# A change to a kernel

A Trainium2 kernel in Tile. Each change is traced through the code before it is run; then its result is given, and at the end why.

## The inputs

From the reference program:

~~~python
D_MODEL = 1024
BATCH = 1
SEQ = 1024
DEPTH = 1
CHUNK = 64
MEM_LEN = 256
EPS = 1e-6
CONV_W = 4
GDN_HEADS = 4
GDN_DK = 128
GDN_DV = 128
GDN_QK = GDN_HEADS * GDN_DK
GDN_VD = GDN_HEADS * GDN_DV
LRU_DIM = D_MODEL // 2
LRU_BLOCKS = 8
LRU_BW = LRU_DIM // LRU_BLOCKS
LRU_C = 8.0
MIX_DIM = GDN_VD + LRU_DIM
IN_SPLITS = (3 * GDN_QK, GDN_VD, GDN_HEADS, GDN_HEADS, LRU_DIM, LRU_DIM)
IN_COLS = 3 * GDN_QK + GDN_VD + 2 * GDN_HEADS + 2 * LRU_DIM
XA_HEADS = 4
XA_DH = D_MODEL // XA_HEADS
PEER_HEADS = 8
PEER_NKEYS = 128
PEER_N = PEER_NKEYS * PEER_NKEYS
PEER_DQ = 256
PEER_DH = PEER_DQ // 2
PEER_TOPK = 16
PEER_BLOCK = 128
kernel_name = 'hybrid_gdn_rglru_peer_block'
~~~

The reference program's inputs, by name, type and shape:

~~~text
x: float32 [1, 1024, 1024]
mem: float32 [1, 256, 1024]
norm_mix_w: float32 [1, 1024]
w_in: float32 [1, 1024, 3080]
conv_qkv_w: float32 [1, 4, 1536]
gdn_a_log: float32 [1, 4]
gdn_dt_bias: float32 [1, 4]
gdn_norm_w: float32 [1, 128]
lru_conv_w: float32 [1, 4, 512]
lru_conv_b: float32 [1, 512]
lru_wa: float32 [1, 8, 64, 64]
lru_ba: float32 [1, 512]
lru_wx: float32 [1, 8, 64, 64]
lru_bx: float32 [1, 512]
lru_lambda: float32 [1, 512]
w_out: float32 [1, 1024, 1024]
norm_xattn_w: float32 [1, 1024]
norm_mem_w: float32 [1, 1024]
xattn_wq: float32 [1, 1024, 1024]
xattn_wkv: float32 [1, 1024, 2048]
xattn_wo: float32 [1, 1024, 1024]
norm_ffn_w: float32 [1, 1024]
peer_wq: float32 [1, 1024, 2048]
peer_subkeys: float32 [1, 8, 2, 128, 128]
peer_u: float32 [1, 16384, 1024]
peer_v: float32 [1, 16384, 1024]
norm_final_w: float32 [1024]
~~~

## The kernel

This version passes the check below. Parts that the changes do not touch are left out, as marked.

~~~python
from contextlib import ExitStack
from math import prod
import concourse.bass as bass
import concourse.tile as tile
from concourse import mybir
from concourse._compat import with_exitstack
F = mybir.dt.float32
BF = mybir.dt.bfloat16
FR = mybir.dt.float32r
I32 = mybir.dt.int32
U32 = mybir.dt.uint32
AF = mybir.ActivationFunctionType
OP = mybir.AluOpType
AX = mybir.AxisListType
D = 1024
S = 1024
T = 256
NB = T // 128
NP = S // T
D0 = T
TD = 2 * T
EC = 8
NC = 128 // EC
NCH = D // 128
H = 4
EPS = 1e-6
MEM = 256
PH = 8
TK = 16
NCAND = 80
BIG = 3.0e38
NROW = 6
RANK = (1, 1, 1, 0)
HOP, SLACK, WAIT = 100.0, 8000.0, 1000.0
SHARE = (6.0, 1.0, 6.0, 1.0)
L_NORM, L_STEP, L_CONV, L_SOFT, L_GATE = 14000.0, 2500.0, 4000.0, 6000.0, 1500.0
PACES = (2800.0, 2800.0, 2800.0, 3500.0)
PACE_G, DENSE = 3500.0, 1316000.0
FIRST = 0
EARLY = T
UNITS = ((0, 1), (128, 1), (256, 2), (512, 2), (768, 2))
CB = 2
LATE = 3
@with_exitstack
def block_kernel(ctx: ExitStack, tc: tile.TileContext, a):
    nc = tc.nc
    pool = nc.gpsimd
    dma = [0.0]
    written = {}
    def part(x):
        lo = x.offset
        return lo, lo + sum(st * (n - 1) for st, n in list(x.ap)[1:])
    def known(x):
        lo, hi = part(x)
        return max([t for (l, h), t in written.get(x.tensor.name, {}).items() if l <= hi and h >= lo],
                   default=0.0)
    def wrote(x, t):
        written.setdefault(x.tensor.name, {})[part(x)] = t
    def moved(n):
        dma[0] = max(dma[0], pe.at) + n / 360.0
        return dma[0] + 2000.0
    class Engine:
        def __init__(self, engine, fixed, rate):
            self.engine, self.fixed, self.rate = engine, fixed, rate
            self.at = self.total = self.end = 0.0
            self.log = []
        def __getattr__(self, op):
            call = getattr(self.engine, op)
            def f(*args, **kw):
                r = call(*args, **kw)
                aps = [x for x in list(args) + list(kw.values()) if isinstance(x, bass.AP)]
                if op == "dma_start":
                    moved(prod(args[0].shape) * 4)
                else:
                    self.spend(aps)
                    self.log.append((r.ins, self.at))
                return r
            return f
        def spend(self, aps, n=0):
            t0 = max([self.at] + [known(x) for x in aps[1:]])
            ns = self.fixed + self.rate * (n or max(prod(x.shape[1:]) for x in aps))
            self.at = t0 + ns
            self.end = max(self.end, self.at)
            self.total += ns
            wrote(aps[0], self.at + HOP)
    class Paced(Engine):
        def __init__(self):
            super().__init__(nc.tensor, 0.0, 0.0)
            self.ns, self.pace, self.real = 0.0, PACES[0], True
        def matmul(self, out, l, r, **kw):
            self.engine.matmul(out, l, r, **kw)
            self.rate = 1.67 if r.dtype == F else 0.42
            self.tick([out, l, r])
        def transpose(self, out, i, ident):
            self.engine.transpose(out, i, ident)
            self.rate = 0.43
            self.tick([out, i])
        def tick(self, aps):
            t = self.at, self.total
            self.spend(aps, prod(aps[-1].shape[1:]))
            self.ns += self.at - t[0] if self.real else self.total - t[1]
            while self.ns > self.pace and (not self.real or dve.at < self.at + SLACK and not late_row()):
                self.ns -= self.pace
                step()
# ... lines 105 to 107 left out
    consts = ctx.enter_context(tc.tile_pool(name="consts", bufs=1))
    small = ctx.enter_context(tc.tile_pool(name="small", bufs=2))
    gat = ctx.enter_context(tc.tile_pool(name="gat", bufs=1))
    early = gat.tile([128, NROW + 2, D], FR, name="rb")
    place = []
    selp = ctx.enter_context(tc.tile_pool(name="sel", bufs=1))
    front, fps = ExitStack(), ExitStack()
    fc = front.enter_context(tc.tile_pool(name="fc", bufs=1))
    psum = fps.enter_context(tc.tile_pool(name="psum", bufs=1, space=bass.MemoryType.PSUM))
    def bank(tag, bufs=2):
        return psum.tile([128, 512], F, name=tag, bufs=bufs)
    identf = consts.tile([128, 128], F, name="identf")
    identb = fc.tile([128, 128], BF, name="identb")
    triu = fc.tile([128, 128], F, name="triu")
    ones = fc.tile([128, 128], F, name="ones")
    negm = fc.tile([128, 128], BF, name="negm")
    iota16 = consts.tile([128, 16], BF, name="iota16")
    wmask = [fc.tile([128, 128], BF, name=f"wm{lv}") for lv in range(7)]
    mix = ExitStack()
    fp = mix.enter_context(tc.tile_pool(name="mix", bufs=1, side="right"))
    qkv = fp.tile([128, 12, T], F, name="qkv")
# ... lines 129 to 131 left out
    st = [fp.tile([128, 4, 128], F, name=n, bufs=2) for n in ("Y", "Xi")]
    jp, pi, pj, rs = [st[0][:, i, :].bitcast(I32) for i in range(4)]
    pool.iota(jp, pattern=[[1, 128]], base=0, channel_multiplier=-1)
    dve.tensor_scalar(identf, jp, 0.0, None, op0=OP.is_equal)
    def masks():
        cs, (m1, rsf, csf) = st[1][:, 0, :].bitcast(I32), [st[1][:, i, :] for i in (1, 2, 3)]
        dve.tensor_scalar(identb, jp, 0.0, None, op0=OP.is_equal)
        dve.tensor_scalar(triu, jp, 0.0, None, op0=OP.is_ge)
        dve.memset(ones, 1.0)
        dve.tensor_scalar(negm, jp, 0.0, -1.0e30, op0=OP.is_lt, op1=OP.mult)
        pool.iota(iota16, pattern=[[1, 16]], base=0, channel_multiplier=0,
                  allow_small_or_imprecise_dtypes=True)
        pool.iota(pi, pattern=[[0, 128]], base=0, channel_multiplier=1)
        pool.iota(pj, pattern=[[1, 128]], base=0, channel_multiplier=0)
        for lv in range(7):
            r, c = (pj, pi) if lv == 0 else (pi, pj)
            dve.tensor_scalar(rs, r, lv, None, op0=OP.logical_shift_right)
            dve.tensor_scalar(cs, c, lv, None, op0=OP.logical_shift_right)
# ... lines 150 to 153 left out
            dve.tensor_copy(rsf, rs)
            dve.scalar_tensor_tensor(m1, m1, 1.0, rsf, op0=OP.is_equal, op1=OP.mult)
            dve.tensor_sub(wmask[lv], identf, m1)
    def to_all(src, n):
        return bass.AP(tensor=src.tensor, offset=src.offset, ap=[[0, 128], [1, n]])
    def bcast_row(src, n, name, p=fc):
        t = p.tile([128, n], F, name=name)
        pool.dma_start(t, to_all(src, n))
        return t
    def ld(name, shape, queue=pool):
        t = fc.tile(list(shape), F, name="c_" + name)
        queue.dma_start(t, a[name])
        return t
# ... lines 167 to 174 left out
    wabh, wabl = [fc.tile([128, 8, 8], FR, name="wab" + n) for n in "hl"]
# ... lines 176 to 181 left out
    def rsqrt(v, n, name):
        ti = small.tile([128, n], I32, name=name + "i")
        y = small.tile([128, n], F, name=name + "y")
        t = small.tile([128, n], F, name=name + "t")
        dve.tensor_scalar(ti, v.bitcast(I32), 1, None, op0=OP.logical_shift_right)
        dve.tensor_scalar(y.bitcast(I32), ti, -1.0, 1597463007.0, op0=OP.mult, op1=OP.add)
        for _ in range(3):
            dve.tensor_mul(t, y, y)
            dve.scalar_tensor_tensor(t, t, -0.5, v, op0=OP.mult, op1=OP.mult)
            dve.scalar_tensor_tensor(y, t, 1.5, y, op0=OP.add, op1=OP.mult)
        return y
    def softplus(x, n, name):
        e = small.tile([128, n], F, name=name + "e")
        d = small.tile([128, n], F, name=name + "d")
        z2 = small.tile([128, n], F, name=name + "z")
# ... lines 197 to 209 left out
    def c8(t):
        return t.rearrange("p (c m) -> p c m", c=8)
    x2d = tc.dram_tile([S, D], F, name="x2d")
    hTd = tc.dram_tile([128, 8, TD], F, name="hTd")
    gd = tc.dram_tile([NC, 128, TD, EC], F, name="gd")
    def wload(src):
        w = wp.tile([128, D], F, name="w", bufs=3)
        sp.dma_start(w, src)
        return c8(w)
    def norm(X, nb, Y, junk):
        ss = small.tile([128, nb], F, name="n_ss")
        for b in range(nb):
            act.activation(junk, X[b], AF.Square, accum_out=ss[:, b:b + 1])
        dve.tensor_scalar(ss, ss, 1.0 / D, EPS, op0=OP.mult, op1=OP.add)
        rstd = rsqrt(ss, nb, "n_")
        for b in range(nb):
            act.activation(Y[b], X[b], AF.Copy, scale=rstd[:, b:b + 1])
        return rstd
    class Both:
        def __init__(self, *t):
            self.t = t
        def __getitem__(self, i):
            return self.t[i[1] // 4][:, i[1] % 4, i[2]]
    class Pair:
        def __init__(self, hi, lo, tmp):
            self.hi, self.lo, self.tmp = hi.bitcast(FR), lo.bitcast(FR), tmp
    def low(i):
        return early[:, 2 * i:2 * i + 2, :].rearrange("p s (c t) -> p (s c) t", c=D // T)
    def transposed(hT, Y, nb, wcol):
        for c in range(8):
            if c:
                yield 0
            pt = bank("tp", 2)
            for b in range(nb):
                pe.transpose(pt[:, b * 128:(b + 1) * 128], Y[b][:, c * 128:(c + 1) * 128], identf)
            hi = hT.hi if isinstance(hT, Pair) else hT
            act.activation(hi[:, c, :], pt[:, :nb * 128], AF.Copy, scale=wcol[:, c:c + 1])
            if hi is not hT:
                dve.scalar_tensor_tensor(hT.lo[:, c, :], pt[:, :nb * 128], wcol[:, c:c + 1],
                                         hi[:, c, :].bitcast(F), op0=OP.mult, op1=OP.subtract)
    def norm_T(p, X, nb, wcol, Y, pair=None):
        hT = p.tile([128, 8, T], F, name="hT", bufs=1)
        junk = hT[:, 0:D // T, :].rearrange("p c t -> p (c t)")
        rstd = norm(X, nb, Y, junk.bitcast(FR) if pair else junk)
        yield list(Y)
        hT = hT[:, :, :nb * 128]
        if pair:
            hT = Pair(hT, *pair)
        yield from transposed(hT, Y, nb, wcol)
        return hT, rstd
    nhi = [0]
    def mm3(out, l, r, start, stop):
        pe.matmul(out, l[0], r[0], start=start, stop=False)
        pe.matmul(out, l[0], r[1], start=False, stop=False)
        pe.matmul(out, l[1], r[0], start=False, stop=stop)
    def proj_T(wname, j, hT, n):
        if isinstance(hT, Pair):
            nhi[0] += 1
            w = wload(a[wname][j])
            hi, lo = [c8(early[:, 4 + 2 * (nhi[0] % 2) + k, :]) for k in range(2)]
            act.copy(hi, w)
            dve.tensor_sub(lo, w, hi.bitcast(F))
            ps = bank("pj")
            for c in range(8):
                mm3(ps[:, :n], (hi[:, c, :], lo[:, c, :]), (hT.hi[:, c, :], hT.lo[:, c, :]), c == 0, c == 7)
        else:
            w = wload(a[wname][j])
            ps = bank("pj")
# ... lines 278 to 281 left out
    def proj(wname, j, lhs, nb, b0=0):
        if isinstance(lhs, Pair):
            ps = yield from proj_T(wname, j, lhs, nb * 128)
            t = lhs.tmp()
            act.copy(t, ps[:, :nb * 128])
            yield [t]
            ps = bank("tp", 2)[:, :nb * 128].rearrange("p (b m) -> p b m", b=nb)
# ... lines 289 to 293 left out
        ps = bank("pj").rearrange("p (b m) -> p b m", b=4)[:, 0:nb, :]
# ... lines 295 to 299 left out
    ealog = fc.tile([128, 4], F, name="ealog")
    sp2 = fc.tile([128, 4], F, name="sp2")
    nsp4 = fc.tile([128, 4], F, name="nsp4")
    hba = fc.tile([128, 2, 4], F, name="hba")
    hcw = fc.tile([128, 12, 4], F, name="hcw")
    def constants():
        masks()
        act.activation(ealog, alog, AF.Exp)
        nlam = small.tile([128, 4], F, name="nlam")
        dve.tensor_scalar(nlam, lpar[:, 3, :], -1.0, None, op0=OP.mult)
        spl = softplus(nlam, 4, "sp4")
        dve.tensor_scalar(sp2, spl, 2.0, None, op0=OP.mult)
        dve.tensor_scalar(nsp4, spl, -4.0, None, op0=OP.mult)
        dve.tensor_scalar(hba, lpar[:, 1:3, :], 0.5, None, op0=OP.mult)
        dve.tensor_scalar(gnw, gnw, 0.5, None, op0=OP.mult)
        dve.tensor_scalar(hcw, convw, 0.5, None, op0=OP.mult)
    def memory(p, KT, VM):
        M = []
        buf = p.tile([128, 8, T], F, name="oT", bufs=1)
# ... lines 319 to 322 left out
        mT, _ = yield from norm_T(p, M, 2, wmemc, M, pair=(low(1), lambda: p.tile([128, T], F, name="pqT", bufs=2)))
        for j in range(8):
            ps = yield from proj_T("wk", j, mT, MEM)
            act.copy(KT[:, j, :], ps[:, :MEM])
        for j in range(8):
            ps = yield from proj("wv", j, mT, 2)
            act.copy(VM[:, :, j * 128:(j + 1) * 128], ps)
    state = [fc.tile([128, 4, 128], F, name=f"St{i}") for i in range(2)]
    def B4(t):
        return t[:, :, None].to_broadcast([128, 4, 128])
    def M4(m):
        return m[:, None, :].to_broadcast([128, 4, 128])
    def b4(tag="gd", bufs=2):
        return bank(tag, bufs).rearrange("p (h d) -> p h d", h=4)
    def load_x(qkv, t0):
        for b, t in enumerate(blocks_of(qkv[:, 4:12, :])):
            sp.dma_start(t, a["x"][t0 + b * 128:t0 + (b + 1) * 128, :])
    def norm_x(fp, qkv):
        X = blocks_of(qkv[:, 4:12, :])
        junk = fp.tile([128, NB, 4, 128], F, name="zs", bufs=1)
        norm(X, NB, X, junk.rearrange("p a b c -> p (a b c)"))
    class Pass:
        def __init__(self, t0):
            self.t0, self.ready, self.x1 = t0, set(), []
        def finished(self):
            return self.t0 in done and (self.t0 > 0 or 128 in done)
    def heads(fp, P, prev, qkv):
        t0, ready = P.t0, P.ready
        def conv(ps, ti, w, out, bias=0.0):
            buf = fp.tile([128, T + 3], F, name="cbuf", bufs=CB)
            dve.tensor_copy(buf[:, 0:3], hist[:, ti, :])
            act.copy(buf[:, 3:3 + T], ps[:, :T])
            dve.tensor_copy(hist[:, ti, :], buf[:, T:T + 3])
            act.activation(out, ps[:, :T], AF.Identity, scale=w[:, 3:4], bias=bias)
            for j in range(3):
                dve.scalar_tensor_tensor(out, buf[:, j:j + T], w[:, j:j + 1], out, op0=OP.mult, op1=OP.add)
        def tmp():
            return fp.tile([128, T], F, name="cy", bufs=CB)
# ... lines 361 to 363 left out
        hT = fp.tile([128, 8, T], F, name="hT", bufs=1)
        if prev:
            X = blocks_of(qkv[:, 4:12, :])
# ... lines 367 to 371 left out
        ps = bank("pj", 2)
        for c in range(8):
            if t0 < EARLY:
                mm3(ps[:8, :T], (wabh[:, c, :], wabl[:, c, :]), (hT.hi[:, c, :], hT.lo[:, c, :]), c == 0, c == 7)
            else:
                pe.matmul(ps[:8, :T], wab[:, c, :], hT[:, c, :], start=c == 0, stop=c == 7)
        abT = fp.tile([128, T], F, name="cth", bufs=1)[:8, :]
        act.copy(abT, ps[:8, :T])
        pt = bank("tp", 2)
        for b in range(NB):
            pe.transpose(pt[:, b * 8:(b + 1) * 8], abT[:, b * 128:(b + 1) * 128], identf[:8, :8])
        ab = small.tile([128, NB, 8], F, name="ab")
        act.copy(ab, pt[:, :NB * 8])
        if t0 == 0:
            constants()
        xg = small.tile([128, NB, 4], F, name="xg")
        dve.tensor_add(xg, ab[:, :, 0:4], dtb[:, None, :].to_broadcast([128, NB, 4]))
        spg = softplus(xg.rearrange("p a b -> p (a b)"), NB * 4, "spg").rearrange("p (a b) -> p a b", b=4)
        g = small.tile([128, NB, 4], F, name="g")
        dve.scalar_tensor_tensor(g, spg, -1.0, ealog[:, None, :].to_broadcast([128, NB, 4]),
                                 op0=OP.mult, op1=OP.mult)
        beta = small.tile([128, NB, 4], F, name="beta")
        act.activation(beta, ab[:, :, 4:8], AF.Tanh, scale=0.5)
        dve.tensor_scalar(beta, beta, 1.0, 0.5, op0=OP.add, op1=OP.mult)
        for j in (4, 5, 6, 7, 8, 9, 10, 11, 0, 1, 2, 3):
# ... lines 397 to 399 left out
            y = fp.tile([128, T], F, name="cy", bufs=CB)
            conv(ps, j, hcw[:, j, :], y)
            th = fp.tile([128, T], F, name="cth", bufs=1)
            act.activation(th, y, AF.Tanh)
            dve.scalar_tensor_tensor(qkv[:, j, :], th, 1.0, y, op0=OP.add, op1=OP.mult)
        zs = fp.tile([128, NB, 4, 128], F, name="zs", bufs=1)
        yl = fp.tile([128, 4, T], F, name="yl", bufs=1)
        P.g, P.beta, P.zs, P.yl = g, beta, zs, yl
        def side():
            for j in range(4):
                ps = yield from proj("wz", j, hT, NB)
                th = fp.tile([128, T], F, name="cth", bufs=1).rearrange("p (b m) -> p b m", b=NB)
# ... lines 412 to 414 left out
            for j in range(4):
                ps = yield from proj_T("wA", 12 + j, hT, T)
                xf = fp.tile([128, T], F, name="lxf", bufs=1)
# ... lines 418 to 420 left out
                ge = fp.tile([128, T], F, name="lge", bufs=1)
# ... lines 422 to 427 left out
                tx = fp.tile([128, T], F, name="ltx", bufs=1)
                act.activation(tx, px, AF.Tanh, scale=0.5, bias=hba[:, 1, j:j + 1])
                dve.scalar_tensor_tensor(tx, tx, 1.0, xf, op0=OP.add, op1=OP.mult)
                tr = fp.tile([128, T], F, name="ltr", bufs=1)
                act.activation(tr, pr, AF.Tanh, scale=0.5, bias=hba[:, 0, j:j + 1])
                rc = fp.tile([128, T], F, name="lrc", bufs=1)
# ... lines 434 to 448 left out
    def delta(fp, P, qkv, after):
        t0, ready, x1 = P.t0, P.ready, P.x1
        g, beta, zs, yl = P.g, P.beta, P.zs, P.yl
        y = Both(qkv[:, 0:4, :], yl)
        def out(b0, b1):
            while not ready >= {"y", *range(b0, b1)} or t0 and t0 not in read:
                yield None
            if not x1:
                x1.append(att.tile([128, NB, D], F, name="X1", bufs=1))
                sp.dma_start(x1[0], rows(a["x"], t0, NB))
            X = x1[0][:, b0:b1, :]
            for j in range(8):
                ps = yield from proj("wout", j, y, b1 - b0, b0)
                add_cols(X, j, ps)
            done[t0 + b0 * 128] = X
        ps = bank("gd", 2)
        pe.matmul(ps[:, :NB * 4], triu, g.rearrange("p b h -> p (b h)"), start=True, stop=True)
        ngc = small.tile([128, NB, 4], F, name="ngc")
        act.activation(ngc, ps[:, :NB * 4], AF.Copy, scale=-1.0)
        egc = small.tile([128, NB, 4], F, name="egc")
        act.activation(egc, ngc, AF.Exp, scale=-1.0)
        cgb = small.tile([128, NB, 4], F, name="cgb")
        dve.scalar_tensor_tensor(cgb, egc, -1.0, beta, op0=OP.mult, op1=OP.mult)
        def f4(name, bufs=1):
            return fp.tile([128, 4, 128], F, name=name, bufs=bufs)
        def sq_sum(src, dst):
            for h in range(H):
                jk = fp.tile([128, 128], BF, name="gjunk", bufs=1)
                act.activation(jk, src[:, h, :], AF.Square, accum_out=dst[:, h:h + 1])
        def prepare(b):
            tok = slice(b * 128, (b + 1) * 128)
# ... lines 480 to 485 left out
            E = f4("E")
            for h in range(H):
                act.activation(E[:, h, :], gr[:, h * 128:(h + 1) * 128], AF.Exp, bias=ngc[:, b, h:h + 1])
            egl = small.tile([128, 4], F, name="egl")
            act.activation(egl, gr.rearrange("p (h d) -> p h d", h=4)[:, :, 127], AF.Exp)
            yield 0
            ss = small.tile([128, 8], F, name="g_ss")
# ... lines 493 to 503 left out
            rq = small.tile([128, 4], F, name="rq")
# ... lines 505 to 511 left out
        for b in range(NB):
# ... lines 513 to 534 left out
            knT = f4("knT")
            act.copy(knT, pk)
            yield L_STEP
            pk = b4("tp")
            for h in range(H):
                pe.transpose(pk[:, h, :], kb[:, h, :], identf)
            kbT = f4("g2")
            act.copy(kbT, pk)
            yield L_STEP
            pa = b4()
            for h in range(H):
                pe.matmul(pa[:, h, :], knT[:, h, :], kbT[:, h, :], start=True, stop=True)
            TT = f4("TT")
            dve.tensor_mul(TT, pa, E)
            dve.copy_predicated(TT, M4(identf.bitcast(I32)), M4(ones))
            Y = f4("Y", 2)
# ... lines 551 to 555 left out
            dve.tensor_mul(at, pat, E)
            pre = prepare(b + 1) if b + 1 < NB else iter(())
            yield L_STEP
            px = b4("tp")
            for h in range(H):
                pe.transpose(px[:, h, :], Y[:, h, :], identf)
            Xi = f4("Xi", 2)
            act.copy(Xi, px)
            for lv in range(1, 7):
                yield L_STEP
# ... lines 566 to 568 left out
                W = f4("W")
                dve.tensor_mul(W, pp, M4(wmask[lv]))
                if lv < 6:
# ... lines 572 to 575 left out
                    Xi = f4("Xi", 2)
                    act.copy(Xi, pn)
                yield L_STEP
                py = b4()
                for h in range(H):
                    pe.matmul(py[:, h, :], W[:, h, :], Y[:, h, :], start=True, stop=True)
                Y = f4("Y", 2)
                act.copy(Y, py)
                next(pre, None)
            if ci == 0:
                R = vb
            else:
# ... lines 588 to 591 left out
                R = f4("g1")
# ... lines 593 to 599 left out
            vn = f4("Xi", 2)
            act.copy(vn, pv)
            yield L_STEP
            psn = b4()
            for h in range(H):
                pe.matmul(psn[:, h, :], kd[:, h, :], vn[:, h, :], start=True, stop=True)
            if ci == 0:
                act.copy(Sn, psn)
            else:
                for h in range(H):
                    dve.scalar_tensor_tensor(Sn[:, h, :], St[:, h, :], egl[:, h:h + 1], psn[:, h, :],
# ... lines 611 to 623 left out
            if ci == 0:
                act.copy(o, po)
            else:
                dve.tensor_add(o, o, po)
            def normed(b, tok, o, rq):
                so = small.tile([128, 4], F, name="g_so")
                sq_sum(o, so)
                rq2 = small.tile([128, 4], F, name="rq2")
# ... lines 632 to 637 left out
                    yield None
                for h in range(H):
                    dve.scalar_tensor_tensor(o[:, h, :], o[:, h, :], rq2[:, h:h + 1],
                                             zs[:, b, h, :], op0=OP.mult, op1=OP.mult)
                yield [o]
                py = b4("tp")
                for h in range(H):
                    pe.transpose(py[:, h, :], o[:, h, :], identf)
                act.activation(qkv[:, 0:4, tok], py, AF.Copy, scale=gnw)
                ready.add(b)
            yield Stream(normed(b, tok, o, rq), RANK[1], SHARE[0])
            if t0 == 0 and b == 0:
                yield Stream(out(0, 1), FIRST, SHARE[0])
        yield from out(0 if t0 else 1, NB)
        while not P.finished():
            yield None
    def add_cols(X, j, ps):
        js = slice(j * 128, (j + 1) * 128)
        dve.tensor_add(X[:, :, js], X[:, :, js], ps)
    def rows(t, t0, nb):
        return t[t0:t0 + nb * 128, :].rearrange("(b p) m -> p b m", b=nb)
    def blocks_of(buf, nb=NB):
        return [buf[:, 4 * b:4 * b + 4, :].rearrange("p c t -> p (c t)") for b in range(nb)]
    done = {}
    read, chosen = set(), set()
    def attend(fp, t0, nb, KT, VM):
        n, X = nb * 128, done[t0]
        Xb = [X[:, b, :] for b in range(nb)]
        oT = fp.tile([128, 8, T], F, name="oT", bufs=1)
        hT, _ = yield from norm_T(fp, Xb, nb, wxac, blocks_of(oT, nb))
        def query(h):
            qT = fp.tile([128, 2, T], F, name="xqT", bufs=2)
            for i in range(2):
                ps = yield from proj_T("wq", 2 * h + i, hT, n)
                act.copy(qT[:, i, :n], ps[:, :n])
            return qT
        qT = yield from query(0)
        for h in range(H):
            yield [qT]
            P = []
            for b in range(nb):
                sc = bank("sc", 2)
                for i in range(2):
                    pe.matmul(sc[:, :MEM], qT[:, i, b * 128:(b + 1) * 128], KT[:, 2 * h + i, :],
                              start=i == 0, stop=i == 1)
                mx = small.tile([128, 1], F, name="mx")
                dve.tensor_reduce(mx, sc[:, :MEM], axis=AX.X, op=OP.max)
                dve.tensor_scalar(mx, mx, -1.0 / 16.0, None, op0=OP.mult)
                p = fp.tile([128, MEM], F, name="xp", bufs=2)
                sm = small.tile([128, 1], F, name="xsm")
                act.activation(p, sc[:, :MEM], AF.Exp, scale=1.0 / 16.0, bias=mx, accum_out=sm)
                dve.reciprocal(sm, sm)
                act.activation(p, p, AF.Copy, scale=sm)
                P.append(p)
            yield 0
            if h < H - 1:
                qT = yield from query(h + 1)
            yield P
            pT = fp.tile([128, 2, T], F, name="xpT", bufs=1)
            for i in range(2):
                ptp = bank("tp", 2)
                for b in range(nb):
                    pe.transpose(ptp[:, b * 128:(b + 1) * 128], P[b][:, i * 128:(i + 1) * 128], identf)
                act.copy(pT[:, i, :n], ptp[:, :n])
            yield [pT]
            for i in range(2):
                po = bank("sc", 2)[:, :n]
                dc = 2 * h + i
                for m in range(2):
                    pe.matmul(po, VM[:, m, dc * 128:(dc + 1) * 128], pT[:, m, :n], start=m == 0, stop=m == 1)
                act.copy(oT[:, dc, :n], po)
        yield [oT]
        for j in range(8):
            ps = yield from proj("wo", j, oT, nb)
            add_cols(X, j, ps)
        sp.dma_start(rows(x2d, t0, nb), X)
        xT = fp.tile([128, 8, T], F, name="oT", bufs=1)
        hT, rstd = yield from norm_T(fp, Xb, nb, wffc, blocks_of(xT, nb))
        read.add(t0 + n)
        if D0 <= t0 < D0 + TD:
            sp.dma_start(hTd[:, :, t0 - D0:t0 - D0 + n], hT)
        rs = consts.tile([128, nb], F, name=f"rs3_{t0}")
        dve.tensor_copy(rs, rstd)
        while t0 >= T and t0 not in chosen:
            yield None
        s12 = [selp.tile([128, 16, TK], F, name=f"s12_{(t0 // 128 + b) % 2}", bufs=1) for b in range(nb)]
        i12 = [selp.tile([128, 16, TK], U32, name=f"i12_{(t0 // 128 + b) % 2}", bufs=1) for b in range(nb)]
        def query(r):
            ps = yield from proj_T("pwq", r, hT, n)
            qT = fp.tile([128, T], F, name="pqT", bufs=2)
            act.copy(qT[:, :n], ps[:, :n])
            return qT
        ahead = yield from query(0)
        for r in range(16):
            qT = ahead
            if r < 15:
                ahead = yield from query(r + 1)
            yield [qT]
            sk = fp.tile([128, 128], F, name="subk", bufs=2)
            sp.dma_start(sk, a["subk"][r])
            sc = bank("sc", 2)
            for b in range(nb):
                pe.matmul(sc[:, b * 128:(b + 1) * 128], qT[:, b * 128:(b + 1) * 128], sk,
                          start=True, stop=True)
            sc = sc.rearrange("p (b k) -> p b k", b=4)
            for b in range(nb):
                top16(fp, s12[b][:, r, :], i12[b][:, r, :], sc[:, b, :], 128)
            yield 0
        def choose():
            if not t0:
                for c in live:
                    c.had = 0.0
            first.rank = RANK[0]
            for b in range(nb):
                sel = yield from select(selp, fp, s12[b], i12[b], t0 + b * 128)
                if sel is not None:
                    add_block(t0 + b * 128, rs[:, b:b + 1], *sel)
            chosen.add(t0 + n)
        while t0 and t0 not in chosen:
            yield None
        if t0 + n < S:
            yield Stream(choose(), RANK[0] if t0 else 0, SHARE[1])
        else:
            late.append(choose())
    def top16(p, vals, ind, src, n):
        dve.max(vals[:, 0:8], src)
        dve.max_index(ind[:, 0:8], vals[:, 0:8], src)
        w = p.tile([128, n], F, name=f"mr{n}", bufs=2)
        dve.match_replace(w, vals[:, 0:8], src, -BIG)
        dve.max(vals[:, 8:16], w)
        dve.max_index(ind[:, 8:16], vals[:, 8:16], w)
    def select(p, keep, s12, i12, row):
        def pt(name, dt=F):
            return p.tile([128, PH, TK], dt, name=name, bufs=1)
        cand = p.tile([128, PH, NCAND], F, name="cand", bufs=1)
        v = s12.rearrange("p (h t) k -> p h t k", t=2)
        s1, s2 = v[:, :, 0, :], v[:, :, 1, :]
        dve.tensor_add(cand[:, :, 0:16], s2, s1[:, :, 0:1].to_broadcast([128, PH, 16]))
        for i in range(1, 8):
            dve.tensor_add(cand[:, :, 8 + 8 * i:16 + 8 * i], s2[:, :, 0:8],
                           s1[:, :, i:i + 1].to_broadcast([128, PH, 8]))
        dve.tensor_add(cand[:, :, 72:80], s1[:, :, 8:16], s2[:, :, 0:1].to_broadcast([128, PH, 8]))
        best = p.tile([128, PH, TK], F, name="best", bufs=1)
        pos = p.tile([128, PH, TK], U32, name="pos", bufs=1)
        for h in range(PH):
            top16(p, best[:, h, :], pos[:, h, :], cand[:, h, :], NCAND)
            yield 1000
        dense = D0 <= row < D0 + TD
        gt = keep.tile([128, PH, TK], F, name=f"gate_{row}") if dense else gat.tile([128, PH, TK], F, name="gate", bufs=(S - TD) // 128)
        dve.tensor_sub(gt, best, best[:, :, 0:1].to_broadcast([128, PH, TK]))
        act.activation(gt, gt, AF.Exp)
        sm = small.tile([128, PH], F, name="gsum")
        dve.tensor_reduce(sm, gt, axis=AX.X, op=OP.add)
        dve.reciprocal(sm, sm)
        dve.tensor_mul(gt, gt, sm[:, :, None].to_broadcast([128, PH, TK]))
        lowi = cand[:, :, 0:TK].bitcast(I32)
        low, pf, t1 = pt("low"), pt("pf"), pt("t1")
        ii, jj = pt("ii", BF), pt("jj", BF)
        dve.tensor_scalar(lowi, pos.bitcast(I32), 7, None, op0=OP.bitwise_and)
        dve.tensor_copy(low, lowi)
        dve.tensor_copy(pf, pos)
        dve.tensor_sub(t1, pf, low)
        dve.scalar_tensor_tensor(pf, t1, 64.5, low, op0=OP.is_lt, op1=OP.mult)
        dve.tensor_scalar(jj, t1, 8.0, 8.0, op0=OP.is_equal, op1=OP.mult)
        dve.tensor_add(jj, jj, pf)
        dve.scalar_tensor_tensor(low, t1, 64.5, low, op0=OP.is_gt, op1=OP.mult)
        dve.tensor_scalar(t1, t1, 0.125, -1.0, op0=OP.mult, op1=OP.add)
        dve.scalar_tensor_tensor(ii, t1, 0.0, low, op0=OP.max, op1=OP.add)
        e = []
        ib = p.tile([128, PH, 2, TK], BF, name="ib", bufs=1)
        dve.tensor_copy(ib, i12.rearrange("p (h t) k -> p h t k", t=2))
        for t, sel in ((0, ii), (1, jj)):
            et = keep.tile([128, PH, TK], F, name=f"e{t}_{row}") if dense else pt(f"e{t}")
            for h in range(0, PH, PH // 2):
                hs, sh = slice(h, h + PH // 2), [128, PH // 2, TK, 16]
                oh = p.tile(sh, BF, name="oh", bufs=1)
                act.copy(oh, sel[:, hs, :, None].to_broadcast(sh))
                dve.tensor_tensor(oh, oh, iota16[:, None, None, :].to_broadcast(sh), op=OP.is_equal)
                dve.tensor_mul(oh, oh, ib[:, hs, t, None, :].to_broadcast(sh))
                for n in (8, 4, 2):
                    dve.tensor_add(oh[:, :, :, 0:n], oh[:, :, :, 0:n], oh[:, :, :, n:2 * n])
                dve.tensor_add(et[:, hs, :], oh[:, :, :, 0], oh[:, :, :, 1])
                yield 1000
            e.append(et)
        if dense:
            slots[(row - D0) // 128] = (e[0], e[1], gt)
            return None
        idx = gat.tile([128, PH * TK], I32, name="idx", bufs=(S - TD) // 128)
        dve.scalar_tensor_tensor(idx, e[0].rearrange("p h k -> p (h k)"), 128.0,
                                 e[1].rearrange("p h k -> p (h k)"), op0=OP.mult, op1=OP.add)
        return idx, gt
    slots = {}
    def gates(p, hT):
        iot = p.tile([128, 128, 4], BF, name="iot", bufs=1)
        pool.iota(iot, pattern=[[1, 128], [0, 4]], base=0, channel_multiplier=0,
                  allow_small_or_imprecise_dtypes=True)
        keys = p.tile([128, 128], BF, name="keys", bufs=1)
        pool.iota(keys, pattern=[[1, 128]], base=0, channel_multiplier=0,
                  allow_small_or_imprecise_dtypes=True)
        e1T = p.tile([128, TD], BF, name="e1T", bufs=1)
        e2T = p.tile([128, TD], BF, name="e2T", bufs=1)
        gtT = p.tile([128, TD], F, name="gtT", bufs=1)
        stage = {}
        def slots_of(t0):
            for b in range(t0 // 128, (t0 + T) // 128):
                for t, dst in zip(slots[b], (e1T, e2T, gtT)):
                    ps = bank("gd")
                    pe.transpose(ps[:, 0:128], t.rearrange("p h k -> p (h k)"), identf)
                    act.copy(dst[:, b * 128:(b + 1) * 128], ps[:, 0:128])
        def gated(t0):
            o1 = p.tile([128, 128, 4], BF, name="oh1", bufs=2)
            o2 = p.tile([128, 4, 128], F, name="oh2", bufs=2)
            bc, tb = [128, 128, 4], [128, 4, 128]
            dve.tensor_tensor(o1, iot, e1T[:, None, t0:t0 + 4].to_broadcast(bc), op=OP.is_equal)
            dve.tensor_tensor(o2, keys[:, None, :].to_broadcast(tb),
                              e2T[:, t0:t0 + 4, None].to_broadcast(tb), op=OP.is_equal)
            og = p.tile([128, 4, 128], F, name="ohg", bufs=2)
            for t in range(4):
                act.activation(og[:, t, :], o1[:, :, t], AF.Copy, scale=gtT[:, t0 + t:t0 + t + 1])
            return o2, og
        def products(t0, o2, og):
            ps = bank("gd").rearrange("p (t e) -> p t e", t=4)
            for t in range(4):
                pe.matmul(ps[:, t, :], o2[:, t, :], og[:, t, :], start=True, stop=True)
            yield 0
            at = t0 % 16
            if at == 0:
                stage[0] = p.tile([128, NC, 16, EC], F, name="stage", bufs=2)
            act.copy(stage[0][:, :, at:at + 4, :].rearrange("p c t k -> p t c k"),
                     ps.rearrange("p t (c k) -> p t c k", k=EC))
            if at == 12:
                act.dma_start(gd[:, :, t0 - 12:t0 + 4, :].rearrange("c e t k -> e c t k"), stage[0])
        for t0 in range(0, TD, T):
            while D0 + t0 + T not in chosen:
                yield None
            dense_h(hT, t0)
            slots_of(t0)
            begun.add(D0 + t0)
            yield 1
            nxt = gated(t0)
            for t in range(t0, t0 + T, 4):
                cur, nxt = nxt, gated(t + 4) if t + 4 < t0 + T else None
                yield [cur[1]]
                yield from products(t, *cur)
    def dense_h(hT, t0):
        hi, lo = hT
        for c in range(0, 8, 2):
            h, l = [x[:, c:c + 2, t0:t0 + T] for x in hT]
            sp.dma_start(l.bitcast(F), hTd[:, c:c + 2, t0:t0 + T])
            act.copy(h, l.bitcast(F))
            dve.tensor_sub(l, l.bitcast(F), h.bitcast(F))
    def u_raw(p, j):
        raw = p.tile([128, D], F, name="ur", bufs=2)
        sp.dma_start(raw, a["ut"][j])
        return raw
    def v_raw(p, j):
        raw = p.tile([128, D], F, name="vr", bufs=2)
        sp.dma_start(raw, a["v"][j * 128:(j + 1) * 128, :])
        return raw
    def dense(p1, p, ps, hT, raws, rawv):
        hhi, hlo = hT
        NT = TD // 128
        res = [[ps.tile([128, 512], F, name=f"po{t}{d}") for d in range(2)] for t in range(NT - 1)]
        acc = p.tile([128, D], F, name="acc", bufs=1)
        row3 = D0 + TD - 128
        sp.dma_start(acc, x2d[row3:row3 + 128, :])
        def split(raw, name, bufs):
            hi = p1.tile([128, D], FR, name=name + "h", bufs=bufs)
            lo = p1.tile([128, D], FR, name=name + "l", bufs=bufs)
            act.copy(hi, raw)
            dve.tensor_sub(lo, raw, hi.bitcast(F))
            return hi, lo
        G = [None]
        A, V, g2 = {}, {}, [None]
        def hidden(j):
            if j % EC == 0:
                G[0] = p.tile([128, TD, EC], F, name="G", bufs=2)
                sp.dma_start(G[0], gd[j // EC])
            u = raws.pop(0) if raws else u_raw(p1, j)
            uh, ul = [c8(t) for t in split(u, "u", 2)]
            h = ps.tile([128, TD], F, name="dh")
            for c in range(8):
                mm3(h, (uh[:, c, :], ul[:, c, :]), (hhi[:, c, :], hlo[:, c, :]), c == 0, c == 7)
            if j % 2 == 0:
                g2[0] = p.tile([128, TD, 2], F, name="dg", bufs=2)
            g = g2[0]
            act.activation(g[:, :, j % 2], h, AF.Gelu_apprx_tanh)
            if j % 2:
                dve.tensor_mul(g, g, G[0][:, :, j % EC - 1:j % EC + 1])
                ah = p.tile([128, 2, TD], FR, name="dah", bufs=2)
                al = p.tile([128, 2, TD], FR, name="dal", bufs=2)
                g = g.rearrange("p t k -> p k t")
                act.copy(ah, g)
                dve.tensor_sub(al, g, ah.bitcast(F))
                for k in range(2):
                    A[j - 1 + k] = (ah[:, k, :], al[:, k, :])
        def values(j):
            V[j] = split(rawv.pop(0) if rawv else v_raw(p1, j), "v", 3)
        xs = []
        def add_res(t):
            x = xs[0][:, t, :]
            for d in range(2):
                ds = slice(d * 512, (d + 1) * 512)
                dve.tensor_add(x[:, ds], x[:, ds], res[t][d])
            finish(x, D0 + t * 128, xs[0][:, NT - 1, :])
        def out(j):
            def part(o, i, t, d, start, stop):
                ts, ds = slice(t * 128, (t + 1) * 128), slice(d * 512, (d + 1) * 512)
                mm3(o, [x[:, ts] for x in A[i]], [x[:, ds] for x in V[i]], start, stop)
            def last(d):
                o = ps.tile([128, 512], F, name="po3")
                for i in (j - 1, j):
                    part(o, i, NT - 1, d, i < j, i == j)
                ds = slice(d * 512, (d + 1) * 512)
                dve.tensor_add(acc[:, ds], acc[:, ds], o)
            if j == 124:
                xs.append(p.tile([128, TD, EC], F, name="G", bufs=2).rearrange("p (t d) k -> p t (d k)", t=4))
                sp.dma_start(xs[0][:, 0:NT - 1, :],
                             x2d[D0:row3, :].rearrange("(t p) m -> p t m", p=128))
            if j % 2:
                last(0)
            for t in range(NT - 1):
                for d in range(2):
                    part(res[t][d], j, t, d, j == 0, j == 127)
                if j == 127:
                    add_res(t)
            if j % 2:
                last(1)
                for i in (j - 1, j):
                    A.pop(i), V.pop(i)
        hidden(0)
        values(0)
        hidden(1)
        for j in range(128):
            if j + 1 < 128:
                values(j + 1)
            if j + 2 < 128:
                hidden(j + 2)
            for _ in range(LATE):
                next(late[0], None)
            out(j)
        finish(acc, row3, xs[0][:, NT - 1, :])
    todo, fetched, stepped = [], [], [0]
    blocks = {}
    def add_block(row, rs, idx, gt):
        blocks[row] = dict(rs=rs, idx=idx, gt=gt)
        todo.extend((row, ph, k) for ph in "uv" for k in range(128))
    turn = [0]
    def row_of(i):
        if not place:
            rb = gat.tile([128, NROW + 2, D], F, name="rb")
            place.extend(rb[:, k, :] for k in range(NROW + 2))
        return place[i]
    def slot():
        turn[0] += 1
        return row_of(turn[0] % NROW)
    def fetch():
        row, ph, k = todo.pop(0)
        B = blocks[row]
        if (ph, k) == ("u", 0):
            B["h"] = row_of(NROW)
            sp.dma_start(B["h"], x2d[row:row + 128, :])
            B["w"] = slot()
            sp.dma_start(B["w"], to_all(a["wffn"], D))
        t = slot()
        pool.indirect_dma_start(
            out=t, out_offset=None, in_=a[ph],
            in_offset=bass.IndirectOffsetOnAxis(ap=B["idx"][:, k:k + 1], axis=0))
        fetched.append((row, ph, k, t, moved(4.0 * 128 * D)))
    def late_row():
        return bool(fetched) and fetched[0][4] > max(dve.at, pe.at) + WAIT
    def behind(r, land):
        past = [i for i, t in dve.log[:-1] if t <= land + WAIT][-1:] + steps[-1:]
        for i in past:
            tc.add_manual_dep(r.ins, i.name, mybir.DependencyInfo(
                mybir.DependencyClass.NoSync, mybir.DependencyReason.DATA), reason="rows")
        steps.append(r.ins)
        del dve.log[:-200]
    steps = []
    def step():
        while todo and len(fetched) < NROW - 1:
            fetch()
        if not fetched:
            return False
        row, ph, k, t, land = fetched.pop(0)
        stepped[0] += 1
        B = blocks[row]
        if ph == "u":
            if k == 0:
                dve.scalar_tensor_tensor(B["h"], B["h"], B["rs"], B["w"], op0=OP.mult, op1=OP.mult)
                B["hd"] = gat.tile([128, 128], F, name="hdot", bufs=1)
            behind(dve.scalar_tensor_tensor(t, t, 1.0, B["h"], op0=OP.mult, op1=OP.mult,
                                            accum_out=B["hd"][:, k:k + 1]), land)
            if k == 120:
                B["x"] = row_of(NROW + 1)
                sp.dma_start(B["x"], x2d[row:row + 128, :])
            if k == 127:
                B["a"] = gat.tile([128, 128], F, name="ga", bufs=1)
                act.activation(B["a"], B["hd"], AF.Gelu_apprx_tanh)
                dve.tensor_mul(B["a"], B["a"], B["gt"].rearrange("p h k -> p (h k)"))
        else:
            behind(dve.scalar_tensor_tensor(B["x"], t, B["a"][:, k:k + 1], B["x"],
                                            op0=OP.mult, op1=OP.add), land)
            if k == 127:
                finish(B["x"], row, t)
        return True
    def finish(X, row, jk):
        ss = small.tile([128, 1], F, name="f_ss")
        act.activation(jk, X, AF.Square, accum_out=ss)
        dve.tensor_scalar(ss, ss, 1.0 / D, EPS, op0=OP.mult, op1=OP.add)
        r = rsqrt(ss, 1, "f_")
        dve.scalar_tensor_tensor(X, X, r, wfin, op0=OP.mult, op1=OP.mult)
        sp.dma_start(a["out"][row:row + 128, :], X)
    live, late = [], []
    def together(*streams):
        live.extend(streams)
        while live:
            ready = [c for c in live if c.at <= pe.at]
            if ready:
                c = min(ready, key=lambda x: (x.rank, x.had / x.share))
            else:
                c = min(live, key=lambda x: x.at)
            t = pe.total
# ... lines 1061 to 1072 left out
            if isinstance(ns, list):
                c.at = max([pe.at] + [known(x) for x in ns])
            elif ns is None:
                others = [x.at for x in live if x is not c]
                c.at = max(pe.at, min(others)) + 1.0 if others else pe.at
            else:
                c.at = max(pe.at, act.end, dve.end) if ns else pe.at
    class Stream:
        def __init__(self, pieces, rank, share):
            self.pieces, self.rank, self.share = pieces, rank, share
            self.at = self.had = 0.0
    act.copy(wabh, wab)
    dve.tensor_sub(wabl, wab, wabh.bitcast(F))
    norm_x(fp, qkv)
    hist = fc.tile([128, 16, 3], F, name="hist")
    dve.memset(hist, 0.0)
    lstate = fc.tile([128, 4], F, name="lstate")
    dve.memset(lstate, 0.0)
    def mixed():
        def chain(i, prev):
            P = Pass(i * T)
            yield from heads(fp, P, prev, qkv)
            yield from delta(fp, P, qkv, lambda: chain(i + 1, P))
            if i == NP - 1:
                over.add(0)
# ... lines 1098 to 1104 left out
    def gated():
        d0 = ctx.enter_context(tc.tile_pool(name="dnh", bufs=1, side="right"))
        hT.extend(d0.tile([128, 8, TD], FR, name=n) for n in ("hT_h", "hT_l"))
        with tc.tile_pool(name="gb", bufs=1, side="right") as p:
            yield from gates(p, hT)
    def attended():
        yield from memory(att, KT, VM)
        first.rank = FIRST
        for t0, nb in UNITS:
            while t0 not in done:
                yield None
            yield from attend(att, t0, nb, KT, VM)
        while D0 + TD - T not in begun:
            yield None
        front.close()
        d1 = ctx.enter_context(tc.tile_pool(name="duv", bufs=1))
# ... lines 1121 to 1125 left out
    wp = front.enter_context(tc.tile_pool(name="wp", bufs=1))
    att = front.enter_context(tc.tile_pool(name="att", bufs=1))
    KT = att.tile([128, 8, MEM], F, name="KT")
    VM = att.tile([128, 2, D], F, name="VM")
# ... lines 1130 to 1132 left out
    with tc.tile_pool(name="dn", bufs=1, side="right") as d2, \
            tc.tile_pool(name="dps", bufs=1, space=bass.MemoryType.PSUM) as dps:
        pe.pace, pe.real = DENSE / (2.0 * (S - TD) - stepped[0]), False
        dense(dn[0], d2, dps, hT, raws, rawv)
    while step():
        pass
def kernel(**inputs):
# ... lines 1140 to 1142 left out
    def get(n):
        return np.asarray(inputs[n])
    def cols(w, m):
        k, n = w.shape
        return np.ascontiguousarray(
            w.reshape(8, 128, n // m, m).transpose(2, 1, 0, 3).reshape(n // m, 128, 8 * m))
    def ch(v):
        r = v.reshape(v.shape[:-1] + (-1, 128))
        r = np.moveaxis(r, (-1, -2), (0, 1))
        return np.ascontiguousarray(r)
# ... lines 1153 to 1155 left out
    def blockdiag(w):
        o = np.zeros((128, 4, 128), w.dtype)
        for t in range(4):
            for s in range(2):
                o[s * 64:(s + 1) * 64, t, s * 64:(s + 1) * 64] = w[2 * t + s]
        return o
# ... lines 1162 to 1184 left out
    aps = {k: nc.dram_tensor("in_" + k, v.shape, mybir.dt.from_np(v.dtype), kind="ExternalInput").ap()
           for k, v in arrays.items()}
    aps["out"] = nc.dram_tensor("out_0", (S, D), F, kind="ExternalOutput").ap()
# ... lines 1188 to 1192 left out
~~~

## The check

Each version is built for the chip and then run in the instruction-level simulator with its race detector on. The run must end, and the outputs must be finite and agree with the reference within bounds. A version can fail by a data race, a semaphore race, a deadlock, NaN or inf, wrong values, a read of memory that it has not written, or a refusal by the build. The simulator fills memory that was never written with NaN and refuses most reads of bytes that still belong to an earlier tile. Tile gives a tile its slot at its first write; tiles of one tag take their slots in the order in which the code first writes them, while other ready work may be reordered; a deadlock over slots is found when the kernel is built.

## Change 1, to the kernel above

~~~diff
--- before.py
+++ after.py
@@ -849,7 +849,7 @@
             o2 = p.tile([128, 4, 128], F, name="oh2", bufs=2)
             bc, tb = [128, 128, 4], [128, 4, 128]
             dve.tensor_tensor(o1, iot, e1T[:, None, t0:t0 + 4].to_broadcast(bc), op=OP.is_equal)
-            dve.tensor_tensor(o2, keys[:, None, :].to_broadcast(tb),
+            (pool if t0 % 8 else dve).tensor_tensor(o2, keys[:, None, :].to_broadcast(tb),
                               e2T[:, t0:t0 + 4, None].to_broadcast(tb), op=OP.is_equal)
             og = p.tile([128, 4, 128], F, name="ohg", bufs=2)
             for t in range(4):
~~~

### Trace

1. The diff has one hunk, in `gated(t0)` inside `gates`. The `is_equal` that fills `o2` (tag `oh2`, bufs 2, F, [128,4,128]) is issued through `pool` when `t0 % 8` is non-zero and through `dve` otherwise. It touches `o2`, `keys`, `e2T`, and indirectly the model state in `Engine` (`dve.at`, `dve.log`, `written`). Tags, shapes and slices are unchanged.

2. Which object is `pool` here? `pool = nc.gpsimd` is set at the top of `block_kernel`. `gates(p, hT)` names its tile pool `p`, and no printed line in `gates` or `gated` rebinds `pool`; `gates` itself calls `pool.iota(iot, ...)`. The name resolves to the GpSimd engine. The conditional expression is parenthesised, so `.tensor_tensor` applies to either choice.

3. Trips by hand. `t` runs in steps of 4. `gated(0)`: 0 % 8 = 0, VectorE. `gated(4)`: 4, GpSimd. `gated(8)`: VectorE. A middle trip, `gated(128)`: VectorE; `gated(132)`: GpSimd. In the first pass the last is `gated(252)`: 252 % 8 = 4, GpSimd. The second pass starts at `gated(256)` on VectorE and ends at `gated(508)` on GpSimd. Of 128 tiles, 64 move.

4. Are the operands legal for GpSimd? `o2`, `keys` and `e2T` all come from `p`, the pool `gb` opened without a PSUM space, so all are in SBUF; the Trainium skill's PSUM page bars GpSimd only from PSUM. All three start at partition 0 and cover 128. The views have a partition dimension and two free dimensions, with zero steps for broadcasts: `keys` repeats over 4, `e2T` over 128. The GPSIMD page describes TENSOR_TENSOR as an ordinary two-input loop there; whether every comparison is accepted, the Trainium skill does not say. No printed rule refuses `is_equal`, and this stays a residual risk.

5. Are the values equal? `keys` holds 0..127 in BF and `e2T` holds an index below 128 in BF, both exact. Equality writes 1.0 or 0.0 into F. The fp32 elementwise path makes no rounding difference, so `products` multiplies the same one-hot rows.

6. Who writes each operand first? `keys` is written by `pool.iota(keys, ...)` at the start of `gates`. `e2T` columns are written by `act.copy(dst[:, b * 128:(b + 1) * 128], ps[:, 0:128])` in `slots_of(t0)`, called before the first `gated(t0)` of each 256 columns. `gated(252)` reads columns 252..255, inside blocks 0 and 1. `nxt` never crosses the pass, because of `t + 4 < t0 + T`. No byte is read before its write.

7. Can two GpSimd instructions race on `keys`? Consecutive Pool instructions are not a barrier between cores. The iota writes partition k's row and the compare reads the same row, so each core reads what it wrote itself; Tile also tracks that dependency. The compare on VectorE at `t0 = 0` has the cross-engine dependency it already had.

8. Slot reuse: `gated(8)` takes the `oh2` slot of `gated(0)`, `gated(12)` that of `gated(4)`. The release depends on the four matmuls `pe.matmul(ps[:, t, :], o2[:, t, :], og[:, t, :], ...)`, and Tile records them through the tile whatever engine wrote it. `cur` and `nxt` are the only two live tiles, and two slots suffice.

9. Could the GpSimd queue form a cycle? It also carries `pool.indirect_dma_start` for row fetches, which wait for VectorE to finish with a row. A compare for `t` waits for matmuls of `t-8`, whose inputs were all written earlier in code. Every dependency, the manual ones in `behind` included, points from an earlier instruction to a later one, so a schedule exists. A fetch may be delayed behind a compare, but that is time only.

10. Does the model break? `pool` is not an `Engine`, so the GpSimd compare skips `wrote`, and `known(o2)` may be 0.0 or old. `gates` yields `[cur[1]]`, which is `og`, still written through `act`. `dve.at` grows less, so `step()` and stream choices may move. `behind` takes `[-1:]` of a filtered list, which tolerates fewer log entries. Pacing changes issue order, and the gates on `chosen`, `done` and `begun` are sets unaffected by time.

11. Shared SBUF port: a VectorE instruction with two SBUF inputs excludes a GpSimd reader for its duration, as the SBUF page says. That lock blocks and releases; it changes no value.

12. Weighing: no certain fault was found. The riskiest new access is the GpSimd write into `o2` read by the PE matmul; it closes on Tile's tracking of `oh2` and its release after those matmuls. What remains is a builder refusal of the comparison on GpSimd, or a shifted schedule. The forecast is a pass.

Verdict before the run: it passes the check (chance of passing: 80 in 100).

### Result

The version was refused by the build.

~~~text
AssertionError: tensor_tensor on nc.gpsimd: is_equal with in0 dt.bfloat16, in1 dt.bfloat16 and out dt.float32 has no Pool-engine datapath: with a floating-point out the Pool engine runs only pow, or add, subtract and mult on floating-point inputs (neuron-cc: NCC_IBIR766 "the Pool engine only supports pow/add/subtract/mult for float TensorTensor", or NCC_IXCG966 / NCC_IXCG083 when in0 is a 32- or 64-bit integer); use nc.vector.tensor_tensor
  line 1064, in together: ns = next(c.pieces)
  line 1109, in gated: yield from gates(p, hT)
  line 879, in gates: cur, nxt = nxt, gated(t + 4) if t + 4 < t0 + T else None
  line 852, in gated: (pool if t0 % 8 else dve).tensor_tensor(o2, keys[:, None, :].to_broadcast(tb),
~~~

## Trying a fix

The build refuses `tensor_tensor` on `nc.gpsimd`: `is_equal` with bfloat16 inputs and a float32 out has no Pool datapath, which for a floating-point out offers only pow, or add, subtract and mult on floating-point inputs. `keys` and `e2T` are BF and `o2` is F. `gated(0)` takes `dve`; `nxt = gated(4)` has 4 % 8 = 4, takes `pool`, and is the first call refused. The changed engine selector set it off; step 4 named the risk but forecast a pass. A repair that keeps Pool in this step must give Pool an operation it has and still deliver 1.0 or 0.0 in `o2`. Pool can form `keys - e2T`, and VectorE can compare that one tensor with zero in place. The other printed compute calls on `pool` are iotas, so no other place has this slip.

~~~diff
--- before.py
+++ after.py
@@ -850,6 +850,11 @@
             bc, tb = [128, 128, 4], [128, 4, 128]
             dve.tensor_tensor(o1, iot, e1T[:, None, t0:t0 + 4].to_broadcast(bc), op=OP.is_equal)
-            (pool if t0 % 8 else dve).tensor_tensor(o2, keys[:, None, :].to_broadcast(tb),
-                              e2T[:, t0:t0 + 4, None].to_broadcast(tb), op=OP.is_equal)
+            if t0 % 8:
+                pool.tensor_tensor(o2, keys[:, None, :].to_broadcast(tb),
+                                   e2T[:, t0:t0 + 4, None].to_broadcast(tb), op=OP.subtract)
+                dve.tensor_scalar(o2, o2, 0.0, None, op0=OP.is_equal)
+            else:
+                dve.tensor_tensor(o2, keys[:, None, :].to_broadcast(tb),
+                                  e2T[:, t0:t0 + 4, None].to_broadcast(tb), op=OP.is_equal)
             og = p.tile([128, 4, 128], F, name="ohg", bufs=2)
             for t in range(4):
~~~

The message lists `subtract` with floating-point inputs as supported. Differences of integers from 0 to 127 are exact in F, so comparison with 0.0 gives the same one-hot rows. Tile orders the Pool write before the in-place VectorE compare, and that before the matmuls. No tile is added, and `dve` again records `o2`. The new risk is Pool sharing its queue with row fetches while VectorE waits on it; all dependencies still run forward in code order, so a pass is likely. Chance of passing: 88 in 100.

The patched version passed the check.

The run confirms that Pool takes the BF `subtract` into F and that the values agree; it was not run on a chip. The patch cures the fault and adds no unneeded order. It gives up part of the change: VectorE still issues a compare for all 128 `o2` tiles, and on 64 of them waits for Pool. "step 4 named the risk but forecast a pass" is wrong in its second half: the forecast stands in step 12.

## Why change 1 failed

The deciding rule comes from the build's message: a Pool `tensor_tensor` with a floating-point output has a short list of operations, and comparison is not on it. In the passing kernel the compare that fills `o2` stood on `dve` for every `t0`, which kept it clear of the rule.

On a chip. The build refuses this version, so no program exists and nothing reaches a chip.

The trace in hindsight. Step 4 stopped short of the deciding question. It settled memory, partitions and views, then wrote "No printed rule refuses `is_equal`, and this stays a residual risk." Legality of the operation itself for this engine, with these dtypes, was left open and then counted towards a pass. The op and the dtypes were all printed, but the restriction itself first appears in the message.

Step 5 also went too far: it reasoned about the rounding of a Pool path for `is_equal` that this instruction does not have. Its point that the indices are exact still holds, and the subtraction in the patched version rests on it. Step 12 did name a builder refusal of the comparison, but ranked it below a pass. The count in step 3, 64 of 128 tiles moved, is right. Step 10 calls `done` a set, but the code makes it a dict with `done = {}`; the slip plays no part in the failure.

To carry over. When an elementwise instruction is moved from VectorE to GpSimd, check the instruction kind, the ALU op and the input and output dtypes together: a Pool `tensor_tensor` with a floating-point output runs only `pow`, or `add`, `subtract` and `mult` on floating-point inputs, so it has no `is_equal`. In this case a Pool `subtract` followed by a VectorE comparison with zero was accepted.
